# A change to a kernel

A Trainium2 kernel in Tile for eight cores. Each change is traced through the code before it is run; then its result is given, and at the end why.

## The inputs

From the reference program:

~~~python
D_MODEL = 1024
BATCH = 1
SEQ = 1024
DEPTH = 1
DEC_BATCH = 1
DEC_SEQ = 1024
PAST_LEN = 128
N_META = 16
GRID_W = 64
HEAD_DIM = 64
N_Q_HEADS = 8
N_KV_HEADS = 2
ATTN_WIDTH = N_Q_HEADS * HEAD_DIM
KV_WIDTH = N_KV_HEADS * HEAD_DIM
LRU_WIDTH = D_MODEL - ATTN_WIDTH
LRU_BLOCKS = 8
LRU_BLOCK_W = LRU_WIDTH // LRU_BLOCKS
IN_WIDTH = ATTN_WIDTH + 2 * KV_WIDTH + 2 * LRU_WIDTH
CONV_W = 4
CONV_LEFT = 2
LRU_C = 8.0
ROPE_AXIS_DIM = HEAD_DIM // 2
ROPE_THETA = 10000.0
Q_BLOCK = 128
FFN_HIDDEN = -(-8 * D_MODEL // (3 * 256)) * 256
EPS = 1e-6
kernel_name = "hymba_griffin_axial_gqa_encoder"
_drawn_inputs = setup_float32
def setup_float32(seed: int = 0) -> dict:
    key = jax.random.key(0)
    ks = jax.random.split(key, 24)
    f32 = jnp.float32
    nrm = lambda k, shape, scale: scale * jax.random.normal(k, shape, f32)
    gain = lambda k, shape: 1.0 + 0.02 * jax.random.normal(k, shape, f32)
    u = jax.random.uniform(ks[14], (DEPTH, 2, LRU_WIDTH), f32, minval=0.9, maxval=0.999)
    s = u ** (1.0 / LRU_C)
    lru_lam = jnp.log(s) - jnp.log1p(-s)
    return {
        "x_prompt": jax.random.normal(ks[0], (BATCH, SEQ, D_MODEL), f32),
        "x_sample": jax.random.normal(ks[1], (DEC_BATCH, DEC_SEQ, D_MODEL), f32),
        "meta_tokens": nrm(ks[2], (N_META, D_MODEL), 1.0),
        "norm_mix_g": gain(ks[3], (DEPTH, D_MODEL)),
        "w_in": nrm(ks[4], (DEPTH, D_MODEL, IN_WIDTH), D_MODEL ** -0.5),
        "q_norm_g": gain(ks[5], (DEPTH, HEAD_DIM)),
        "k_norm_g": gain(ks[6], (DEPTH, HEAD_DIM)),
        "conv_w": nrm(ks[7], (DEPTH, CONV_W, LRU_WIDTH), CONV_W ** -0.5),
        "conv_b": nrm(ks[8], (DEPTH, LRU_WIDTH), 0.01),
        "lru_w_a": nrm(ks[9], (DEPTH, 2, LRU_BLOCKS, LRU_BLOCK_W, LRU_BLOCK_W), LRU_BLOCK_W ** -0.5),
        "lru_b_a": nrm(ks[10], (DEPTH, 2, LRU_WIDTH), 0.01),
        "lru_w_x": nrm(ks[11], (DEPTH, 2, LRU_BLOCKS, LRU_BLOCK_W, LRU_BLOCK_W), LRU_BLOCK_W ** -0.5),
        "lru_b_x": nrm(ks[12], (DEPTH, 2, LRU_WIDTH), 0.01),
        "lru_lam": lru_lam,
        "attn_out_g": gain(ks[15], (DEPTH, ATTN_WIDTH)),
        "lru_out_g": gain(ks[16], (DEPTH, LRU_WIDTH)),
        "w_out": nrm(ks[17], (DEPTH, D_MODEL, D_MODEL), D_MODEL ** -0.5),
        "norm_ffn_g": gain(ks[18], (DEPTH, D_MODEL)),
        "w_gate_up": nrm(ks[19], (DEPTH, D_MODEL, 2 * FFN_HIDDEN), D_MODEL ** -0.5),
        "w_down": nrm(ks[20], (DEPTH, FFN_HIDDEN, D_MODEL), FFN_HIDDEN ** -0.5),
        "final_norm_g": gain(ks[21], (D_MODEL,)),
    }
def setup_float32(seed=0):
    import zlib
    import numpy as np
    out = dict(_drawn_inputs(seed))
    spreads = {}
    factors = {'q_norm_g': 4.66,
     'k_norm_g': 4.675,
     'lru_b_a': 21.95,
     'lru_b_x': 8.0,
     'attn_out_g': 14.993,
     'lru_out_g': 15.025,
     'norm_ffn_g': 5.18,
     'final_norm_g': 7.489}
    for name, (base, spread) in spreads.items():
        noise = np.random.default_rng([zlib.crc32(name.encode()), seed]).standard_normal(out[name].shape)
        drawn = base * np.exp(spread * noise) if base else spread * noise
        out[name] = __import__('jax').numpy.asarray(drawn.astype(out[name].dtype))
    for name, factor in factors.items():
        out[name] = (out[name] * factor).astype(out[name].dtype)
    return out
def setup_inputs():
    return {k: jnp.asarray(v).astype(jnp.bfloat16) for k, v in setup_float32(0).items()}
~~~

## The kernel

This version passes the check below. Parts that the changes do not touch are left out, as marked.

~~~python
import numpy as np
import concourse.bass as bass
from concourse import mybir
from concourse.libnrt import ArmIdentity
from concourse.replica_groups import get_dma_mask_from_physical
F32 = mybir.dt.float32
BF = mybir.dt.bfloat16
ACT = mybir.ActivationFunctionType
ALU = mybir.AluOpType
AX = mybir.AxisListType
EPS = 1e-6
D = 1024
NE = 24
TT = 256 + NE
GROUPS = [list(range(8))]
NW = 16
NW2 = 6
DEPTH = 3
KVW = 772
def input_shard_spec():
    return {}
def _core_table():
# ... lines 23 to 37 left out
def kernel(tc, ins, outs):
    nc = tc.nc
    V, S, G, T, SY = nc.vector, nc.scalar, nc.gpsimd, nc.tensor, nc.sync
    table = nc.inline_tensor(_core_table(), name="core_table")
    ident_d = nc.inline_tensor(np.eye(128, dtype=np.float32), name="ident_f32")
    TW = 148
# ... lines 44 to 49 left out
    ENG = mybir.EngineType
    es = contextlib.ExitStack()
    with es:
        cst = es.enter_context(tc.sbuf_pool(name="cst", bufs=1))
        wp = es.enter_context(tc.sbuf_pool(name="wp", bufs=1))
        keep = es.enter_context(tc.sbuf_pool(name="keep", bufs=1))
        pp = es.enter_context(tc.psum_pool(name="pp", bufs=1))
        def ps(tag, shape, dt=F32, name="ps"):
            return pp.tile(shape, dt, name=name, tag=tag, bufs={"A": 2, "B": 2, "M": 1, "O": 1, "F": 2}[tag])
        x_sb = keep.tile([128, 3, D], BF, name="x_sb")
        tab = cst.tile([128, TW], F32, name="tab")
        idf = cst.tile([128, 128], F32, name="idf")
        idb = cst.tile([128, 128], BF, name="idb")
        prow0 = cst.tile([8, 128], BF, name="prow0")
        prow1 = cst.tile([44, 128], BF, name="prow1")
        prow2 = cst.tile([16, 128], BF, name="prow2")
        gq = cst.tile([128, 64], BF, name="gq")
        gk = cst.tile([128, 64], BF, name="gk")
# ... lines 68 to 85 left out
        def dep(i, j):
            tc.add_manual_dep(i.ins, j.ins.name, mybir.DependencyInfo(mybir.DependencyClass.Sync, mybir.DependencyReason.DATA), reason="order")
        def wload(name, src, pool=None):
            t = wp.tile([128, 8, 256], BF, name=name, tag="w", bufs=NW) if pool is None else pool.tile([128, 8, 256], BF, name=name, tag="w2", bufs=NW2)
            i = SY.dma_start(out=t[:] if src.shape[1] == 8 else t[:].rearrange("p (k h) n -> p k (h n)", k=2), in_=src)
            wring.append(i)
            if len(wring) > DEPTH:
                dep(i, wring[-1 - DEPTH])
            return t
        win = {}
        def load_win(c):
            win[c] = wload("win%d" % c, ins["w_in"][0, :, c * 256:(c + 1) * 256].rearrange("(k p) n -> p k n", p=128))
# ... lines 98 to 109 left out
        wbd = cst.tile([128, 2, 8, 128], BF, name="wbd")
# ... lines 111 to 122 left out
        def wo_ap(k, half):
            return wo[k // 2][:, (k % 2) * 4 + half * 2:(k % 2) * 4 + half * 2 + 2, :]
        gusrc = ins["w_gate_up"][0].rearrange("(k p) (two n) -> p k two n", p=128, two=2)
        def load_gu(j, tagn="", pool=None):
            return [wload("gu%s%d_%d" % (tagn, j, two), gusrc[:, :, two, j * 256:(j + 1) * 256], pool) for two in range(2)]
        def load_k2(name, src, pool=None):
            return wload(name, src.rearrange("(k p) n -> p k n", p=128), pool)
        wk = es.enter_context(tc.sbuf_pool(name="wk", bufs=1))
        was = contextlib.ExitStack()
        wa = was.enter_context(tc.sbuf_pool(name="wa", bufs=1))
        onesf = cst.tile([128, 128], F32, name="onesf")
        onesb = cst.tile([128, 1], BF, name="onesb")
        mhalf = cst.tile([128, 8], F32, name="mhalf")
        rx = cst.tile([128, 3], F32, name="rx")
        ssx = cst.tile([128, 3], F32, name="ssx")
        warm = cst.tile([128, 1], F32, name="warm")
        gmix = cst.tile([128, 8], F32, name="gmix")
        prm = cst.tile([128, 44], F32, name="prm")
        prm2 = cst.tile([128, 16], F32, name="prm2")
        gffn, gao, glo = prm2[:, 0:8], prm2[:, 8:12], prm2[:, 12:16]
        hba = cst.tile([128, 16], F32, name="hba")
        sh = cst.tile([128, 8], F32, name="sh")
        s64 = cst.tile([128, 8], F32, name="s64")
        dcv = cst.tile([128, 16, 128], BF, name="dcv")
        CK = cst.tile([128, 64], F32, name="CK")
        SK = cst.tile([128, 64], F32, name="SK")
        CQ = cst.tile([128, 64], F32, name="CQ")
        SQ = cst.tile([128, 64], F32, name="SQ")
        kv_mine = keep.tile([128, KVW], BF, name="kv_mine")
        kv_all = keep.tile([128, 8, KVW], BF, name="kv_all", tag="kv")
        kT_m = keep.tile([128, 2, 16], BF, name="kT_m")
        V_m = keep.tile([16, 2, 65], BF, name="V_m")
        xT = keep.tile([128, 8, TT], BF, name="xT", tag="xT")
        qT = [keep.tile([128, 8, 128], BF, name="qT%d" % s) for s in range(2)]
        yg = keep.tile([128, 2, 4, 128], BF, name="yg")
        oT = keep.tile([128, 4, 2, 128], BF, name="oT")
        h = keep.tile([128, 2, D], F32, name="h")
        krot = wa.tile([128, 6, 128], BF, name="krot")
        junk = wk.tile([128, D], BF, name="junk")
        slab = [wa.tile([128, 4, 150], BF, name="slab%d" % s) for s in range(2)]
        ext = wa.tile([128, 4, NE], BF, name="ext")
        gl = wk.tile([128, 4, 256], BF, name="gl")
        glg = wk.tile([128, 4, 256], BF, name="glg")
        kraw = wa.tile([128, 3, 2, 64], F32, name="kraw")
        Rb = wa.tile([128, TT], F32, name="Rb")
        is0, not0, not7 = tab[:, 128:129], tab[:, 129:130], tab[:, 130:131]
        ssa = cst.tile([128, 2, 2], F32, name="ssa")
        ra = cst.tile([128, 2], F32, name="ra")
        rl = cst.tile([128, 2], F32, name="rl")
        ssh = cst.tile([128, 2, 2], F32, name="ssh")
        rf = cst.tile([128, 2], F32, name="rf")
        ssf = cst.tile([128, 2, 2], F32, name="ssf")
        rfin = cst.tile([128, 2], F32, name="rfin")
        G.memset(krot[:, :, 64:65], 1.0)
        G.memset(kv_mine[:, 512:KVW], 1.0)
        G.memset(V_m[:], 1.0)
        for s in range(2):
            G.memset(slab[s][:, :, 0:2], 0.0)
        def rsqrt(out, ss, scale, n):
            V.tensor_scalar(out=out, in0=ss, scalar1=scale, scalar2=EPS, op0=ALU.mult, op1=ALU.add)
            G.tensor_tensor(out=out, in0=out, in1=mhalf[:, 0:n], op=ALU.pow)
        epsb = cst.tile([128, 1], F32, name="epsb")
        def rsqrt2(out, ss, scale):
            S.activation(out=out, in_=ss, func=ACT.Sqrt, scale=scale, bias=epsb[:])
            V.reciprocal(out=out, in_=out)
        def swapped(ap, hh):
            return ap.rearrange("p (x h i) -> p x h i", h=2, i=16)[:, :, hh, :]
        es.enter_context(tc.manual_schedule(engines={ENG.PE, ENG.Activation, ENG.DVE}))
        V.memset(onesf[:], 1.0)
        V.memset(onesb[:], 1.0)
        V.memset(mhalf[:], -0.5)
        V.memset(ssx[:], 1024.0)
        V.memset(epsb[:], EPS)
        V.memset(kraw[:, 2, :, :], 1.0)
        V.memset(glg[:], 0.0)
        S.activation(out=warm[:], in_=onesf[:, 0:1], func=ACT.Sqrt)
        for o, ap in late:
            S.dma_start(out=o, in_=ap)
        def pe_warm(n, tag="O", src=None):
            pw = ps(tag, [128, 512], name="pw")
            for _ in range(n):
                r = glg[:, 0:2, :] if src is None else src
                T.matmul(pw[:], lhsT=r.rearrange("p a b -> p (a b)")[:, 0:128] if src is None else idb[:], rhs=r, start=True, stop=True, skip_group_check=True)
        pe_warm(5)
        V.tensor_copy(out=idb[:], in_=idf[:])
        def xtr(s):
            n = 128 if s < 2 else NE
            pt = ps("A", [128, 8, 128], BF, name="xtp")
            for k in range(8):
                T.transpose(pt[:, k, 0:n], x_sb[0:n, s, k * 128:(k + 1) * 128], idb[0:n, 0:n])
            return pt
        def xev(s, pt):
            n = 128 if s < 2 else NE
            V.tensor_tensor(out=xT[:, :, s * 128:s * 128 + n], in0=pt[:, :, 0:n],
                            in1=gmix[:].unsqueeze(2).to_broadcast([128, 8, n]), op=ALU.mult)
        def xsq(s):
            n = 128 if s < 2 else NE
            S.activation(out=junk[0:n, :], in_=x_sb[0:n, s, :], func=ACT.Square, accum_out=ssx[0:n, s:s + 1])
        p0 = ps("M", [128, 8], BF, name="p0")
        T.transpose(p0[:, 0:8], prow0[:], idb[0:8, 0:8])
        V.tensor_copy(out=gmix[:], in_=p0[:, 0:8])
        def pkm(s):
            n = 128 if s < 2 else NE
            pk = ps("B" if s < 2 else "F", [128, 256], name="pk")
            for k in range(8):
                T.matmul(pk[0:n, :], lhsT=xT[:, k, s * 128:s * 128 + n], rhs=win[2][:, k, :], start=(k == 0), stop=(k == 7))
            return pk
        def kev(s, pk):
            n = 128 if s < 2 else NE
            m = 128 if s < 2 else 16
            V.tensor_scalar(out=kraw[0:n, s, :, :], in0=pk[0:n, 0:128].rearrange("p (v d) -> p v d", v=2), scalar1=rx[0:n, s:s + 1], scalar2=None, op0=ALU.mult)
            vdst = kv_mine[:, 512 + s * 130:642 + s * 130].rearrange("p (v d) -> p v d", v=2)[:, :, 0:64] if s < 2 else V_m[:, :, 0:64]
            S.activation(out=vdst, in_=pk[0:m, 128:256].rearrange("p (v d) -> p v d", v=2), func=ACT.Copy, scale=rx[0:m, s:s + 1])
        lam = prm[:, 36:44]
        e1 = wa.tile([128, 8], F32, name="e1")
        e2 = wa.tile([128, 8], F32, name="e2")
        pt0 = xtr(0)
        pt1 = xtr(1)
        p1 = ps("M", [128, 44], BF, name="p1")
        T.transpose(p1[:], prow1[:], idb[0:44, 0:44])
        xsq(0)
        xsq(1)
        S.activation(out=rx[:, 0:2], in_=ssx[:, 0:2], func=ACT.Sqrt, scale=1.0 / D, bias=epsb[:])
        xsq(2)
        S.activation(out=rx[:, 2:3], in_=ssx[:, 2:3], func=ACT.Sqrt, scale=1.0 / D, bias=epsb[:])
        xev(0, pt0)
        V.tensor_copy(out=prm[:], in_=p1[:])
        V.scalar_tensor_tensor(out=e1[:], in0=lam, scalar=-1.0, in1=lam, op0=ALU.mult, op1=ALU.max)
        pe_warm(1)
        pk0 = pkm(0)
        pt2 = xtr(2)
        xev(1, pt1)
        V.reciprocal(out=rx[:, 0:2], in_=rx[:, 0:2])
        pk1 = pkm(1)
        def rtab(g, C_, S_):
            V.tensor_tensor(out=C_, in0=tab[:, 0:64], in1=g[:], op=ALU.mult)
            for hh in range(2):
                V.tensor_tensor(out=swapped(S_, hh), in0=swapped(tab[:, 64:128], hh), in1=swapped(g[:], 1 - hh), op=ALU.mult)
        rtab(gk, CK[:], SK[:])
        kev(0, pk0)
        xev(2, pt2)
        pk2 = pkm(2)
        for a in range(8):
            S.activation(out=dcv[:, a, :], in_=idb[:], func=ACT.Copy, scale=prm[:, a:a + 1])
        kev(1, pk1)
        V.reciprocal(out=rx[:, 2:3], in_=rx[:, 2:3])
        QS = [{}, {}]
        def q_proj(s):
            pq = ps("F", [128, 512], name="pq")
            for c in range(2):
                for k in range(8):
                    T.matmul(pq[:, c * 256:(c + 1) * 256], lhsT=xT[:, k, s * 128:(s + 1) * 128], rhs=win[c][:, k, :], start=(k == 0 and c == 0), stop=(k == 7), skip_group_check=True)
            if s:
                qc = wa.tile([128, 8, 64], F32, name="qc", tag="qs", bufs=5)
            t1 = wa.tile([128, 8, 64], F32, name="qt1_%d" % s, tag="qs", bufs=5)
            t2 = wa.tile([128, 8, 64], F32, name="qt2_%d" % s, tag="qs", bufs=5)
            qn = wa.tile([128, 8, 64], F32, name="qn%d" % s, tag="qs", bufs=5)
            qrot = wa.tile([128, 8, 128], BF, name="qrot%d" % s, tag="qrot")
            qss = wa.tile([128, 8], F32, name="qss%d" % s)
            G.memset(qrot[:, :, 64:65], 0.0)
            p8 = pq[:].rearrange("p (h d) -> p h d", h=8)
            QS[s] = (t1, t2, qn, qrot, qss, qc[:] if s else p8)
            def square():
                if s:
                    S.activation(out=qc[:], in_=p8, func=ACT.Copy, scale=rx[:, 1:2])
                    S.activation(out=t1[:], in_=qc[:], func=ACT.Square)
                else:
                    S.activation(out=t1[:], in_=p8, func=ACT.Square, scale=rx[:, s:s + 1])
            return square
        def q_stat(s):
            t1, t2, qn, qrot, qss, p8 = QS[s]
            V.tensor_reduce(out=qss[:], in_=t1[:], axis=AX.X, op=ALU.add)
            if s == 0:
                rsqrt2(qss[:], qss[:], 1.0 / 64)
            else:
                rsqrt(qss[:], qss[:], 1.0 / 64, 8)
            if s == 0:
                V.tensor_scalar(out=qss[:], in0=qss[:], scalar1=rx[:, s:s + 1], scalar2=None, op0=ALU.mult)
        def q_norm(s):
            t1, t2, qn, qrot, qss, p8 = QS[s]
            (G if s else V).tensor_tensor(out=qn[:], in0=p8, in1=qss[:].unsqueeze(2).to_broadcast([128, 8, 64]), op=ALU.mult)
        def q_rope(s, E, E2, between=lambda: None):
            t1, t2, qn, qrot, qss, p8 = QS[s]
            q4 = qn[:].rearrange("p h (a e i) -> p h a e i", a=2, e=2)
            t4 = t2[:].rearrange("p h (a e i) -> p h a e i", a=2, e=2)
            s4 = SQ[:].rearrange("p (a e i) -> p a e i", a=2, e=2)
            E2.tensor_tensor(out=t1[:], in0=qn[:], in1=CQ[:].unsqueeze(1).to_broadcast([128, 8, 64]), op=ALU.mult)
            for hh in range(2):
                E.tensor_tensor(out=t4[:, :, :, hh, :], in0=q4[:, :, :, 1 - hh, :], in1=s4[:, :, hh, :].unsqueeze(1).to_broadcast([128, 8, 2, 16]), op=ALU.mult)
            between()
            E.tensor_tensor(out=t1[:], in0=t1[:], in1=t2[:], op=ALU.add)
            E.tensor_copy(out=qrot[:, :, 0:64], in_=t1[:])
            E.tensor_tensor(out=qrot[:, :, 65:128], in0=t1[:, :, 0:63], in1=qrot[:, :, 0:63], op=ALU.subtract)
        def q_tr(s, tag="M"):
            qrot = QS[s][3]
            pqt = ps(tag, [128, 8, 128], BF, name="pqt")
            for hd in range(8):
                T.transpose(pqt[:, hd, :], qrot[:, hd, :], idb[:])
            if s:
                return lambda: V.tensor_copy(out=qT[s][:], in_=pqt[:])
            V.tensor_copy(out=qT[s][:], in_=pqt[:])
        qsq = q_proj(0)
        def plm(c):
            pl = ps("A", [128, TT], name="pl")
            for k in range(8):
                T.matmul(pl[:], lhsT=win[3 + c // 2][:, k, (c % 2) * 128:(c % 2) * 128 + 128], rhs=xT[:, k, :], start=(k == 0), stop=(k == 7))
            return pl
        def lev(c, pl):
            for s in range(2):
                V.tensor_tensor(out=slab[s][:, c, 21:149], in0=pl[:, s * 128:s * 128 + 128], in1=Rb[:, s * 128:s * 128 + 128], op=ALU.mult)
                if s == 0:
                    V.tensor_tensor(out=ext[:, c, :], in0=pl[:, 256:TT], in1=Rb[:, 256:TT], op=ALU.mult)
        GX = []
        def pgm(c):
            pg = ps("B", [128, 256], name="pg")
            for k in range(8):
                T.matmul(pg[:], lhsT=win[5 + c // 2][:, k, (c % 2) * 128:(c % 2) * 128 + 128], rhs=xT[:, k, 0:256], start=(k == 0), stop=(k == 7))
            def ev():
                gr = wk.tile([128, 256], F32, name="gr%d" % c, tag="mu", bufs=2)
                gx = wa.tile([128, 256], BF, name="gx%d" % c, tag="gx", bufs=4)
                S.copy(out=gr[:], in_=pg[:])
                G.tensor_tensor(out=gx[:], in0=gr[:], in1=Rb[:, 0:256], op=ALU.mult)
                GX.append(gx)
            return ev
        kf = kraw[:].rearrange("p s v d -> p (s v d)")
        ksq = wa.tile([128, 384], F32, name="ksq", tag="qs", bufs=5)
        kt1 = wa.tile([128, 384], F32, name="kt1", tag="qs", bufs=5)
        kt2 = ksq
        kss = wa.tile([128, 6], F32, name="kss")
        diag = wa.tile([128, TT], F32, name="diag")
        def kchain(lo, hi):
# ... lines 354 to 362 left out
            if lo == 0:
# ... lines 364 to 367 left out
                V.reciprocal(out=kss[:, lo:hi], in_=kss[:, lo:hi])
            yield
            V.tensor_tensor(out=krot[:, lo:hi, 0:64], in0=t3, in1=kss[:, lo:hi].unsqueeze(2).to_broadcast([128, g, 64]), op=ALU.mult)
            V.tensor_copy(out=krot[:, lo:hi, 65:128], in_=krot[:, lo:hi, 0:63])
# ... lines 372 to 378 left out
        for i in range(3):
            n = 128 if i < 2 else NE
            V.tensor_scalar(out=diag[:, i * 128:i * 128 + n], in0=idf[:, 0:n], scalar1=rx[:, i:i + 1], scalar2=None, op0=ALU.mult)
        pkt = ps("O", [128, 4, 128], BF, name="pkt")
        for a in range(4):
            T.transpose(pkt[:, a, :], krot[:, a, :], idb[:])
        kdone = V.tensor_copy(out=kv_mine[:, 0:512], in_=pkt[:].rearrange("p a t -> p (a t)"))
        dep(wbis[0], kdone)
        with tc.collective(replica_groups=GROUPS, shared_outs=[kv_all[:]], sems=1) as cc:
            i0 = cc.remote_dma_broadcast_einops(kv_all[:], kv_mine[:], remote_sem=cc.sems[0], repeat="R p f -> S p R f")
            cc.wait_inc(cc.sems[0], i0, acquire=[kv_all[:]])
        prb = ps("M", [128, TT], name="prb")
        T.matmul(prb[:], lhsT=onesf[:], rhs=diag[:], start=True, stop=True)
        S.copy(out=Rb[:], in_=prb[:])
# ... lines 393 to 403 left out
        def mid():
            lev(0, pl0)
            evs.append(pgm(0))
            pl23.append(plm(2))
            lev(1, pl1)
            pl23.append(plm(3))
# ... lines 410 to 413 left out
        emt = wa.tile([128, 4, 2], BF, name="emt")
        epv = wa.tile([128, 4, 6], BF, name="epv")
        V.tensor_scalar(out=emt[:], in0=ext[:, :, 14:16], scalar1=is0, scalar2=None, op0=ALU.mult)
        V.tensor_scalar(out=epv[:, :, 0:4], in0=ext[:, :, 18:22], scalar1=not0, scalar2=None, op0=ALU.mult)
        def slab_rest(s, E):
            E.tensor_copy(out=slab[s][:, :, 2:18], in_=ext[:, :, 0:16])
            E.tensor_copy(out=slab[s][:, :, 18:19], in_=ext[:, :, 16 + s:17 + s])
            E.tensor_tensor(out=slab[s][:, :, 19:21], in0=epv[:, :, 2 * s:2 * s + 2], in1=emt[:], op=ALU.add)
            E.tensor_scalar(out=slab[s][:, :, 149:150], in0=ext[:, :, 22 + s:23 + s], scalar1=not7, scalar2=None, op0=ALU.mult)
# ... lines 423 to 427 left out
        def kmeta():
            pkm2 = ps("M", [128, 2, 16], BF, name="pkm")
            for a in range(2):
                T.transpose(pkm2[:, a, :], krot[0:16, 4 + a, :], idb[0:16, 0:16])
            V.tensor_copy(out=kT_m[:], in_=pkm2[:])
        L = [{}, {}]
        def flat(t):
            return t[:].rearrange("p c t -> p (c t)")
        def lru_alloc(s):
            w = wa if s == 0 else wk
            L[s].update(
                cc=w.tile([128, 4, 147], BF, name="cc%d" % s),
                tr=(wk.tile([128, 4, 147], F32, name="tr_f", tag="hf", bufs=2), wk.tile([128, 4, 128], F32, name="tr_b", tag="hb", bufs=2)),
                ti=(w.tile([128, 4, 147], BF, name="ti_f%d" % s), w.tile([128, 4, 128], BF, name="ti_b%d" % s)),
                sumt=w.tile([128, 8], F32, name="sumt%d" % s), msum=w.tile([128, 4], F32, name="msum%d" % s),
                a=(w.tile([128, 4, 147], F32, name="a_f%d" % s), w.tile([128, 4, 129], F32, name="a_b%d" % s)),
                u=(w.tile([128, 4, 147], BF, name="u_f%d" % s), w.tile([128, 4, 129], BF, name="u_b%d" % s)),
                pay=w.tile([128, 16], F32, name="pay%d" % s),
                ta=w.tile([128, 2, 4, 9], F32, name="ta%d" % s), tu=w.tile([128, 2, 4, 9], F32, name="tu%d" % s),
                recv=keep.tile([128, 8, 16], F32, name="recv%d" % s))
            G.memset(L[s]["ta"][:], 0.0)
            G.memset(L[s]["tu"][:], 0.0)
        def conv(s, cp, later=False, tag="F"):
            pc = ps(tag, [128, 2, 147], name="pc")
            for ci in range(2):
                c = cp * 2 + ci
                for j in range(4):
                    T.matmul(pc[:, ci, :], lhsT=dcv[:, j * 4 + c, :], rhs=slab[s][:, c, j:j + 147], start=(j == 0), stop=(j == 3), skip_group_check=True)
            def ev():
                for ci in range(2):
                    c = cp * 2 + ci
                    if s == 0:
                        S.activation(out=L[s]["cc"][:, c, :], in_=pc[:, ci, :], func=ACT.Identity, bias=prm[:, 16 + c:17 + c])
                    else:
                        V.tensor_scalar(out=L[s]["cc"][:, c, :], in0=pc[:, ci, :], scalar1=prm[:, 16 + c:17 + c], scalar2=None, op0=ALU.add)
# ... lines 463 to 465 left out
        def gates(s, c, d, tag="F"):
            X = L[s]
            n, o = ((147, 0), (128, 19))[d]
            pgt = ps(tag, [128, 2, 147], name="pgt")
            for gi in range(2):
                T.matmul(pgt[:, gi, 0:n], lhsT=wbd[:, gi, d * 4 + c, :], rhs=X["cc"][:, c, o:147], start=True, stop=True, skip_group_check=True)
            for gi in range(2):
                bias = hba[:, gi * 8 + d * 4 + c:gi * 8 + d * 4 + c + 1]
                dst = (X["tr"], X["ti"])[gi][d][:, c, :]
                kw = dict(accum_out=X["sumt"][:, 4 * d + c:4 * d + c + 1]) if gi == 0 else {}
                S.activation(out=dst, in_=pgt[:, gi, 0:n], func=ACT.Tanh, bias=bias, scale=0.5, **kw)
        def lru_a(s, d):
            X = L[s]
            n = (147, 128)[d]
            for c in range(4):
                S.activation(out=X["a"][d][:, c, 0:n], in_=X["tr"][d][:, c, :], func=ACT.Exp, bias=sh[:, 4 * d + c:4 * d + c + 1], scale=sh[:, 4 * d + c:4 * d + c + 1])
        def lru_ac(s, d, c):
            X = L[s]
            n = (147, 128)[d]
            S.activation(out=X["a"][d][:, c, 0:n], in_=X["tr"][d][:, c, :], func=ACT.Exp, bias=sh[:, 4 * d + c:4 * d + c + 1], scale=sh[:, 4 * d + c:4 * d + c + 1])
        def lru_sum(s):
            X = L[s]
            V.tensor_reduce(out=X["msum"][:], in_=X["tr"][0][:, :, 0:19], axis=AX.X, op=ALU.add)
            V.tensor_tensor(out=X["sumt"][:, 0:4], in0=X["sumt"][:, 0:4], in1=X["msum"][:], op=ALU.subtract)
            V.tensor_tensor(out=X["sumt"][:], in0=X["sumt"][:], in1=sh[:], op=ALU.mult)
            V.tensor_tensor(out=X["sumt"][:], in0=X["sumt"][:], in1=s64[:], op=ALU.add)
            S.activation(out=X["pay"][:, 0:8], in_=X["sumt"][:], func=ACT.Exp)
        def lru_ti(s, d):
            X = L[s]
            n = (147, 128)[d]
            if s == 0:
                G.tensor_scalar(out=X["ti"][d][:], in0=X["ti"][d][:], scalar1=1.0, scalar2=None, op0=ALU.add)
                G.tensor_tensor(out=X["ti"][d][:], in0=X["ti"][d][:], in1=X["cc"][:, :, 147 - n:147], op=ALU.mult)
                return
            V.tensor_scalar(out=X["ti"][d][:], in0=X["ti"][d][:], scalar1=1.0, scalar2=None, op0=ALU.add)
            V.tensor_tensor(out=X["ti"][d][:], in0=X["ti"][d][:], in1=X["cc"][:, :, 147 - n:147], op=ALU.mult)
        def lru_om_a(s, d):
            X = L[s]
            n = (147, 128)[d]
            a = X["a"][d]
            om = wk.tile([128, 4, 147], F32, name="om", tag="om", bufs=2)
            V.scalar_tensor_tensor(out=om[:, :, 0:n], in0=a[:, :, 0:n], scalar=-1.0, in1=a[:, :, 0:n], op0=ALU.mult, op1=ALU.mult)
            V.tensor_scalar(out=om[:, :, 0:n], in0=om[:, :, 0:n], scalar1=1.0, scalar2=0.0, op0=ALU.add, op1=ALU.max)
            return om
        def lru_om_b(s, d, om):
            n = (147, 128)[d]
            mu = wk.tile([128, 4, 147], BF, name="mu", tag="mu", bufs=2)
            S.activation(out=mu[:, :, 0:n], in_=om[:, :, 0:n], func=ACT.Sqrt)
            L[s]["mu%d" % d] = mu
        def lru_scan(s, d):
            X = L[s]
# ... lines 517 to 524 left out
            if d == 0:
                V.memset(u[:, :, 18:19], 0.0)
                h_f = wk.tile([128, 4, 147], F32, name="h_f", tag="hf", bufs=2)
# ... lines 528 to 530 left out
            else:
                G.memset(u[:, :, 128:129], 0.0)
                h_b = wk.tile([128, 4, 129], F32, name="h_b", tag="hb", bufs=2)
                V.tensor_tensor_scan(flat(h_b)[:, ::-1], flat(a)[:, ::-1], flat(u)[:, ::-1], 0.0, ALU.mult, ALU.add)
                V.tensor_copy(out=X["pay"][:, 12:16], in_=h_b[:, :, 0])
        def lru_send(s):
            X = L[s]
            with tc.collective(replica_groups=GROUPS, shared_outs=[X["recv"][:]], sems=1) as cc:
                i0 = cc.remote_dma_broadcast_einops(X["recv"][:], X["pay"][:], remote_sem=cc.sems[0], repeat="R p f -> S p R f")
                cc.wait_inc(cc.sems[0], i0, acquire=[X["recv"][:]])
        def lru_fold(s):
            X = L[s]
            ta, tu = X["ta"], X["tu"]
            tf = wk.tile([128, 2, 4, 9], F32, name="tf%d" % s)
            rv = X["recv"][:].rearrange("p r (w d c) -> p r w d c", w=2, d=2)
            for d in range(2):
                for w, dst in ((0, ta), (1, tu)):
                    src = rv[:, :, w, d, :] if d == 0 else rv[:, ::-1, w, d, :]
                    V.tensor_copy(out=dst[:, d, :, 1:9], in_=src.rearrange("p r c -> p c r"))
            V.tensor_tensor_scan(tf[:].rearrange("p d c j -> p (d c j)"), ta[:].rearrange("p d c j -> p (d c j)"), tu[:].rearrange("p d c j -> p (d c j)"), 0.0, ALU.mult, ALU.add)
            sel = wk.tile([128, 2, 4, 8], F32, name="sel%d" % s)
            V.tensor_tensor(out=sel[:], in0=tf[:, :, :, 0:8], in1=tab[:, 132:148].rearrange("p (d j) -> p d j", d=2).unsqueeze(2).to_broadcast([128, 2, 4, 8]), op=ALU.mult)
            cy = wk.tile([128, 2, 4], F32, name="cy%d" % s)
            V.tensor_reduce(out=cy[:], in_=sel[:], axis=AX.X, op=ALU.add)
            V.tensor_copy(out=X["u"][0][:, :, 18], in_=cy[:, 0, :])
            V.tensor_copy(out=X["u"][1][:, :, 128], in_=cy[:, 1, :])
        def lru_scan2(s, d):
            X = L[s]
            a, u = X["a"][d], X["u"][d]
            g = wk.tile([128, 4, (147, 129)[d]], BF, name="g_%d%d" % (d, s), tag="g_%d" % d)
            sl = slice(None) if d == 0 else slice(None, None, -1)
            V.tensor_tensor_scan(flat(g)[:, sl], flat(a)[:, sl], flat(u)[:, sl], 0.0, ALU.mult, ALU.add)
            X["g%d" % d] = g
        def lru_y(s):
            X = L[s]
            g_f, g_b = X["g0"], X["g1"]
            y = wk.tile([128, 4, 128], BF, name="y%d" % s, tag="y")
            ts = slice(s * 128, s * 128 + 128)
            V.tensor_tensor(out=g_b[:, :, 0:128], in0=g_f[:, :, 19:147], in1=g_b[:, :, 0:128], op=ALU.add)
            V.tensor_tensor(out=y[:], in0=g_b[:, :, 0:128], in1=gl[:, :, ts], op=ALU.mult)
            V.tensor_tensor(out=yg[:, s], in0=g_b[:, :, 0:128], in1=glg[:, :, ts], op=ALU.mult)
            V.tensor_tensor(out=y[:], in0=y[:], in1=y[:], op=ALU.mult)
            X["y"] = y
        def lru_rl(s):
            pss = ps("M", [128, 1], name="pss")
            for c in range(4):
                T.matmul(pss[:], lhsT=L[s]["y"][:, c, :], rhs=onesb[:], start=(c == 0), stop=(c == 3))
            V.tensor_scalar(out=rl[:, s:s + 1], in0=pss[:], scalar1=0.25 / 512, scalar2=EPS, op0=ALU.mult, op1=ALU.add)
            G.tensor_tensor(out=rl[:, s:s + 1], in0=rl[:, s:s + 1], in1=mhalf[:, 0:1], op=ALU.pow)
            G.tensor_scalar(out=rl[:, s:s + 1], in0=rl[:, s:s + 1], scalar1=0.5, scalar2=None, op0=ALU.mult)
        AT = [{}, {}]
        def att_alloc(s):
            AT[s] = dict(mx=wk.tile([128, 8, 2], F32, name="mx%d" % s), mxm=wk.tile([128, 8], F32, name="mxm%d" % s),
                         mz=wk.tile([128, 8, 65], BF, name="mz%d" % s), onat=wk.tile([128, 512], BF, name="onat", tag="onat"))
            G.memset(AT[s]["mz"][:], 0.0)
        def att_meta(s):
            pm = ps("M", [128, 8, 16], name="pmeta")
            for hd in range(8):
                T.matmul(pm[:, hd, :], lhsT=qT[s][:, hd, :], rhs=kT_m[:, hd // 4, :], start=(hd == 0), stop=True, skip_group_check=True)
            return lambda: V.tensor_reduce(out=AT[s]["mxm"][:], in_=pm[:], axis=AX.X, op=ALU.max, negate=True)
        def att_nat(s, hd, half):
            kc = (s * 2 + hd // 4) * 128
            pn = ps("A", [128, 512], name="pn")
            T.matmul(pn[:], lhsT=qT[s][:, hd, :], rhs=kv_all[:, half * 4:half * 4 + 4, kc:kc + 128], start=True, stop=True)
            return lambda: V.tensor_reduce(out=AT[s]["mx"][:, hd, half:half + 1], in_=pn[:], axis=AX.X, op=ALU.max, negate=True)
        def att_mz(s, v):
            att_mz_a(s, v)()
        def att_mz_a(s, v):
            X = AT[s]
            hs = slice(4 * v, 4 * v + 4)
            V.tensor_tensor(out=X["mx"][:, hs, 0], in0=X["mx"][:, hs, 0], in1=X["mx"][:, hs, 1], op=ALU.min)
            V.tensor_tensor(out=X["mz"][:, hs, 64], in0=X["mx"][:, hs, 0], in1=X["mxm"][:, hs], op=ALU.min)
            def fin():
                pmt = ps("M", [65, 4, 128], name="pmt")
                for hd in range(4):
                    T.matmul(pmt[:, hd, :], lhsT=X["mz"][:, 4 * v + hd, :], rhs=idb[:], start=(hd == 0), stop=True, skip_group_check=True)
                S.copy(out=qT[s][64:65, hs, :], in_=pmt[64:65, :, :])
            return fin
        def att_st(s, v, t):
            X = AT[s]
            kc = (s * 2 + v) * 128
            n = 128 if t else 16
            pst = ps("B", [128, 512], name="pst")
            lk = kv_all[:, t - 1, kc:kc + 128] if t else kT_m[:, v, :]
            T.matmul(pst[0:n, :], lhsT=lk, rhs=qT[s][:, 4 * v:4 * v + 4, :].rearrange("p h t -> p (h t)"), start=True, stop=True)
            pT = wk.tile([128, 512], BF, name="pT", tag="pT", bufs=4)
            S.activation(out=pT[0:n, :], in_=pst[0:n, :], func=ACT.Exp, scale=0.125)
            return pT
        def att_pv(s, v, t, pT):
            n = 128 if t else 16
            vc = 512 + (s * 2 + v) * 65
            vv = kv_all[:, t - 1, vc:vc + 65] if t else V_m[:, v, :]
            if t == 0:
                AT[s][v] = ps("O", [128, 4, 65], name="po")
            for hd in range(4):
                T.matmul(AT[s][v][:, hd, :], lhsT=pT[0:n, hd * 128:(hd + 1) * 128], rhs=vv, start=(t == 0 and hd == 0), stop=(t == 8), skip_group_check=True)
        def att_o(s, v):
            X = AT[s]
            po = X[v]
            rs = wk.tile([128, 4], F32, name="rs", tag="rs", bufs=2)
            V.reciprocal(out=rs[:], in_=po[:, :, 64])
            V.tensor_tensor(out=X["onat"][:, v * 256:(v + 1) * 256].rearrange("p (h d) -> p h d", h=4), in0=po[:, :, 0:64], in1=rs[:].unsqueeze(2).to_broadcast([128, 4, 64]), op=ALU.mult)
        def att_tr(s, v):
            onat = AT[s]["onat"]
            vs = slice(v * 256, v * 256 + 256)
            S.activation(out=junk[:, vs], in_=onat[:, vs], func=ACT.Square, accum_out=ssa[:, s, v:v + 1])
            pot = ps("M", [128, 2, 128], BF, name="pot")
            for k in range(2):
                T.transpose(pot[:, k, :], onat[:, (2 * v + k) * 128:(2 * v + k + 1) * 128], idb[:])
            V.tensor_tensor(out=oT[:, 2 * v:2 * v + 2, s, :], in0=pot[:], in1=gao[:, 2 * v:2 * v + 2].unsqueeze(2).to_broadcast([128, 2, 128]), op=ALU.mult)
        def att_ra(s):
            V.tensor_tensor(out=ra[:, s:s + 1], in0=ssa[:, s, 0:1], in1=ssa[:, s, 1:2], op=ALU.add)
            rsqrt(ra[:, s:s + 1], ra[:, s:s + 1], 1.0 / 512, 1)
        def wo_mm(s, part, half):
            hs = slice(half * 512, half * 512 + 512)
            po = ps(("AF", "AB")[s][part], [128, 512], name="p_o")
            for k in range(4):
                T.matmul(po[:], lhsT=yg[:, s, k, :] if part else oT[:, k, s, :], rhs=wo_ap(4 * part + k, half), start=(k == 0), stop=(k == 3))
            def fin():
                V.scalar_tensor_tensor(out=h[:, s, hs], in0=po[:], scalar=(rl if part else ra)[:, s:s + 1], in1=(h if part == s else x_sb)[:, s, hs], op0=ALU.mult, op1=ALU.add)
                if part == s:
                    S.activation(out=junk[:, hs], in_=h[:, s, hs], func=ACT.Square, accum_out=ssh[:, s, half:half + 1])
            return fin
        def ffn_in_a(s):
            V.tensor_tensor(out=rf[:, s:s + 1], in0=ssh[:, s, 0:1], in1=ssh[:, s, 1:2], op=ALU.add)
            rsqrt(rf[:, s:s + 1], rf[:, s:s + 1], 1.0 / D, 1)
        def ffn_in_b(s):
            x2 = wk.tile([128, D], BF, name="x2", tag="x2")
            pt = ps("M", [128, 8, 128], BF, name="x2p")
            for hf in range(2):
                V.tensor_scalar(out=x2[:, hf * 512:hf * 512 + 512], in0=h[:, s, hf * 512:hf * 512 + 512], scalar1=rf[:, s:s + 1], scalar2=None, op0=ALU.mult)
                for k in range(4 * hf, 4 * hf + 4):
                    T.transpose(pt[:, k, :], x2[:, k * 128:(k + 1) * 128], idb[:])
            for hf in range(2):
                V.tensor_tensor(out=x2T[:, s, 4 * hf:4 * hf + 4], in0=pt[:, 4 * hf:4 * hf + 4, :], in1=gffn[:, 4 * hf:4 * hf + 4].unsqueeze(2).to_broadcast([128, 4, 128]), op=ALU.mult)
        def nstep(pend, nat, s):
            if pend:
                pend.pop(0)()
            if nat:
                pend.append(att_nat(s, *nat.pop(0)))
        lru_alloc(0)
        lru_alloc(1)
        att_alloc(0)
        att_alloc(1)
        q_tr(0)
        nat = [(hd, hf) for hd in range(8) for hf in range(2)]
        evs[0]()
        ev1 = pgm(1)
        conv(0, 0)
        conv(0, 1)
        ev1()
        pend = [att_nat(0, *nat.pop(0)), att_nat(0, *nat.pop(0))]
        V.tensor_scalar(out=hba[:], in0=prm[:, 20:36], scalar1=0.5, scalar2=None, op0=ALU.mult)
        V.tensor_scalar(out=e2[:], in0=lam, scalar1=-1.0, scalar2=0.0, op0=ALU.mult, op1=ALU.max)
        V.tensor_tensor(out=e1[:], in0=e1[:], in1=e2[:], op=ALU.add)
        V.tensor_scalar(out=sh[:], in0=e1[:], scalar1=-4.0, scalar2=None, op0=ALU.mult)
        V.tensor_scalar(out=s64[:], in0=sh[:], scalar1=128.0, scalar2=None, op0=ALU.mult)
        next(kmc)
        def gt(i):
            gates(0, i % 4, i // 4)
        def ns(n=1):
            for _ in range(n):
                nstep(pend, nat, 0)
        gt(0)
        gt(1)
        ev = pgm(2)
        ns()
        for _ in kmc:
            pass
        gt(2)
        ev()
        ns()
        ev = pgm(3)
        gt(3)
        ev()
        ns()
        kmeta()
        gt(4)
        ns()
        fm = att_meta(0)
        ns()
        gt(5)
        ns()
        gt(6)
        ns(2)
# ... lines 716 to 727 left out
        ns()
        p2 = ps("M", [128, 16], BF, name="p2")
        T.transpose(p2[:], prow2[:], idb[0:16, 0:16])
        V.tensor_copy(out=prm2[:], in_=p2[:])
# ... lines 732 to 743 left out
        for c in range(4):
            G.tensor_scalar(out=glg[:, c, :], in0=gl[:, c, :], scalar1=glo[:, c:c + 1], scalar2=None, op0=ALU.mult)
        cv1()
        def att_loop(s, v, hook, wait=None):
            pts = {}
            for t in range(9):
                pts[t] = att_st(s, v, t)
                if t >= 2:
                    att_pv(s, v, t - 2, pts.pop(t - 2))
                hook(t)
                yield
            att_pv(s, v, 7, pts.pop(7))
            att_pv(s, v, 8, pts.pop(8))
        def hook0(t):
            if t == 2:
                while pend:
                    ns()
                mz1.append(att_mz_a(0, 1))
                q_stat(1)
            if t == 4:
                mz1.pop()()
                cv()
                q_norm(1)
                q_rope(1, G, G)
# ... lines 768 to 771 left out
        att_o(0, 0)
        lru_scan2(0, 0)
        lru_scan2(0, 1)
        WO = []
        def hook1(t):
            if t == 4:
                att_tr(0, 0)
                lru_y(0)
# ... lines 780 to 789 left out
        WO = [wo_mm(0, 0, 0), wo_mm(0, 0, 1)]
# ... lines 791 to 795 left out
        gates(1, 1, 0, "B")
        pe_warm(2, "F", gl[:, 0:2, :])
        x2T = keep.tile([128, 2, 8, 128], BF, name="x2T", tag="xT")
        ffn_in_b(0)
# ... lines 800 to 805 left out
        actT = [keep.tile([128, 22, 128], BF, name="actT0", tag="actT")]
        def gu_group(s, j, pf, i, two, w):
            for k in range(8):
                T.matmul(pf[:, i, two, :], lhsT=w[two][:, k, i * 128:i * 128 + 128], rhs=x2T[:, s, k, :], start=(k == 0), stop=(k == 7), skip_group_check=True)
        def gu_fin(s, j, pf, pool):
            th = pool.tile([128, 2, 128], F32, name="th", tag="th", bufs=2)
            tg = pool.tile([128, 2, 128], F32, name="tg", tag="tg", bufs=2)
            S.activation(out=th[:], in_=pf[:, :, 0, :], func=ACT.Tanh, scale=0.5)
            def fin():
                V.scalar_tensor_tensor(out=tg[:], in0=th[:], scalar=1.0, in1=pf[:, :, 0, :], op0=ALU.add, op1=ALU.mult)
                V.tensor_tensor(out=actT[s][:, 2 * j:2 * j + 2, :], in0=tg[:], in1=pf[:, :, 1, :], op=ALU.mult)
            return fin
        def filler():
            s = 1
            order = [(hd, hf) for hd in range(8) for hf in range(2)]
            fm = att_meta(s)
            fs = [att_nat(s, *order.pop(0)), att_nat(s, *order.pop(0))]
            om = {}
            yield
            fm()
            seq = [(0, 1), (1, 1), (2, 1), (3, 1)]
            for i in range(8):
                nstep(fs, order, s)
                if seq:
                    c, d = seq.pop(0)
                    gates(s, c, d, "B")
                else:
                    for c in (0, 1):
                        lru_ac(s, (i - 4) // 2, 2 * ((i - 4) % 2) + c)
                if i == 7:
                    mzb = att_mz_a(s, 0)
                yield
            lru_ti(s, 0)
            mzb()
            yield
            om[0] = lru_om_a(s, 0)
            yield
            def hk0(t):
                if t == 0:
                    lru_ti(s, 1)
                else:
                    nstep(fs, order, s)
            yield from att_loop(s, 0, hk0)
            while fs:
                nstep(fs, order, s)
            mzb = att_mz_a(s, 1)
            om[1] = lru_om_a(s, 1)
            lru_sum(s)
            yield
            mzb()
            lru_om_b(s, 0, om[0])
            lru_om_b(s, 1, om[1])
            spare.extend("AA")
            yield
            att_o(s, 0)
            yield
            yield
            yield
            yield
            yield
            def hk1(t):
                if t == 1:
                    lru_scan(s, 0)
                if t == 3:
                    lru_scan(s, 1)
                    lru_send(s)
                if t == 5:
                    att_tr(s, 0)
                if t == 7:
                    lru_fold(s)
                if t == 8:
                    lru_scan2(s, 0)
            yield from att_loop(s, 1, hk1)
            att_o(s, 1)
            yield
            lru_scan2(s, 1)
            yield
            att_tr(s, 1)
            att_ra(s)
            lru_y(s)
            yield
            yield
            yield
            a = wo_mm(s, 0, 0)
            yield
            a()
            a = wo_mm(s, 0, 1)
            yield
            a()
            lru_rl(s)
            yield
            a = wo_mm(s, 1, 0)
            yield
            a()
            a = wo_mm(s, 1, 1)
            yield
            a()
            yield
            ffn_in_a(s)
            yield
            yield
            yield
            ffn_in_b(s)
            yield
        fl, spare = filler(), []
        gfs = []
        for j in range(11):
            pf = ps(spare.pop() if spare else "F", [128, 2, 2, 128], name="pf")
            for i in range(2):
                for two in range(2):
                    gu_group(0, j, pf, i, two, gu[j])
                    if i + two == 2:
                        gfs.append(gu_fin(0, j, pf, wk))
                    next(fl, None)
                    if (i, two) == (0, 1) and gfs:
                        gfs.pop(0)()
        gfs.pop(0)()
        def down(s, pool, gfin, between=lambda: None):
            pd = [ps("A", [128, 512], name="pd") for _ in range(2)]
            for q in range(22):
                i = q if s == 0 else f1order[q // 2] * 2 + q % 2
                for half in range(2):
                    T.matmul(pd[half][:], lhsT=actT[s][:, i, :], rhs=dn[i // 2][:, (i % 2) * 4 + half * 2:(i % 2) * 4 + half * 2 + 2, :], start=(q == 0), stop=(q == 21))
                if q % 2 == 1:
                    between()
            return pd
        gfin = wp2.tile([128, D], BF, name="gfin")
        SY.dma_start(out=gfin[:], in_=ins["final_norm_g"][:].partition_broadcast(128))
        dpool = es.enter_context(tc.tile_pool(name="yd", bufs=1, space=bass.MemoryType.DRAM))
        arms = {a.logical: a for a in (ArmIdentity(k, n=128) for k in range(128))}
        def fin_math(s, pd):
            hh = [slice(half * 512, half * 512 + 512) for half in range(2)]
            for half in range(2):
                V.scalar_tensor_tensor(out=h[:, s, hh[half]], in0=pd[half][:], scalar=0.5, in1=h[:, s, hh[half]], op0=ALU.mult, op1=ALU.add)
                S.activation(out=junk[:, hh[half]], in_=h[:, s, hh[half]], func=ACT.Square, accum_out=ssf[:, s, half:half + 1])
            V.tensor_tensor(out=h[:, s, hh[0]], in0=h[:, s, hh[0]], in1=gfin[:, hh[0]], op=ALU.mult)
            V.tensor_tensor(out=rfin[:, s:s + 1], in0=ssf[:, s, 0:1], in1=ssf[:, s, 1:2], op=ALU.add)
            rsqrt(rfin[:, s:s + 1], rfin[:, s:s + 1], 1.0 / D, 1)
            V.tensor_tensor(out=h[:, s, hh[1]], in0=h[:, s, hh[1]], in1=gfin[:, hh[1]], op=ALU.mult)
            ym[s] = wp2.tile([128, D], BF, name="ym%d" % s, tag="ym", bufs=2)
            V.tensor_scalar(out=ym[s][:], in0=h[:, s, :], scalar1=rfin[:, s:s + 1], scalar2=None, op0=ALU.mult)
        def fin_send(s):
            yd = dpool.tile([1024, D], BF, name="yd%d" % s, addr_space="Local")
            with tc.collective(replica_groups=GROUPS, shared_outs=[yd[:]], sems=1, alternate_barrier_sems=True) as cc:
# ... lines 950 to 962 left out
        def tail():
            s = 1
            LW = 768
            pd = [ps("A", [128, 512], name="pd1"), ps("A", [128, 256], name="pd1"), ps("B", [128, 256], name="pd1")]
            cols = [slice(0, 512), slice(512, 768), slice(768, 1024)]
            pay = [wp2.tile([128, 512], BF, name="pay_0"), wp2.tile([128, 256], BF, name="pay_1"), wp2.tile([128, 258], BF, name="pay_2")]
            own = wp2.tile([128, D], BF, name="ym1", tag="ym", bufs=2)
            hg = [h[:, s, 0:512], wk.tile([128, 256], F32, name="hg1", tag="om", bufs=2)[:]]
            hr = wk.tile([128, 256], F32, name="hg2", tag="om", bufs=2)
            ss3 = wk.tile([128, 4], F32, name="ss3")
            left = keep.tile([128, 7, LW], BF, name="got0", tag="kv")
            right = wp.tile([128, 7, 258], BF, name="got2", tag="w", bufs=NW)
            def send(part, dst, cs=slice(None)):
                with tc.collective(replica_groups=GROUPS, shared_outs=[dst[:, :, cs]], sems=1, alternate_barrier_sems=True) as cc:
                    for arm in tc.SwitchCoreId([ENG.Pool], n=128):
                        r = arm.logical % 8
                        root = arms[arm.logical - r]
                        if r:
                            cc.remote_dma(dst[:, r - 1, cs], pay[part][:], remote_sem=cc.sems[0], pid=root.pa.pnc, routing_id=root.pa.rid,
                                          dma_engine_mask=get_dma_mask_from_physical(arm.pa.phys, root.pa.phys))
                        else:
                            cc.wait_entry_barrier(synchronizes=[dst[:, :, cs]])
                            inc = sum(bin(get_dma_mask_from_physical(arms[arm.logical + q].pa.phys, arm.pa.phys)).count("1") for q in range(1, 8))
                            cc.wait_inc(cc.sems[0], inc, acquire=[dst[:, :, cs]])
            def mm(p, q):
                i = f1order[q // 2] * 2 + q % 2
                o = (i % 2) * 1024
                T.matmul(pd[p][:], lhsT=actT[s][:, i, :], rhs=dn[i // 2][:].rearrange("p a b -> p (a b)")[:, o + cols[p].start:o + cols[p].stop], start=(q == 0), stop=(q == 21))
            def resid(p):
                V.scalar_tensor_tensor(out=h[:, s, cols[p]], in0=pd[p][:], scalar=0.5, in1=h[:, s, cols[p]], op0=ALU.mult, op1=ALU.add)
                S.activation(out=junk[:, cols[p]], in_=h[:, s, cols[p]], func=ACT.Square, accum_out=ss3[:, p:p + 1])
# ... lines 994 to 1016 left out
            with tc.If(pid == 0):
                o3 = outs[s][0, 128:1024, :].rearrange("(r p) d -> p r d", p=128)
                S.dma_start(out=outs[s][0, 0:128, :], in_=own[:])
                rr = wp2.tile([128, 8], F32, name="rr")
# ... lines 1021 to 1030 left out
        actT.append(keep.tile([128, 22, 128], BF, name="actT1", tag="actT"))
        gus = {j: gu[j] for j in range(11)}
        gkv = keep.tile([128, 3, 8, 256], BF, name="gkv", tag="kv")
# ... lines 1034 to 1045 left out
        for jj in range(11):
            j = f1order[jj]
            pf = ps("BF"[jj % 2], [128, 2, 2, 128], name="pf1")
            for i in range(2):
                for two in range(2):
# ... lines 1051 to 1057 left out
~~~

## The check

Each version is built for the chip and then run in the instruction-level simulator with its race detector on. The run must end, and the outputs must be finite and agree with the reference within bounds. A version can fail by a data race, a semaphore race, a deadlock, NaN or inf, wrong values, a read of memory that it has not written, or a refusal by the build. The simulator fills memory that was never written with NaN and refuses most reads of bytes that still belong to an earlier tile. Tile gives a tile its slot at its first write; tiles of one tag take their slots in the order in which the code first writes them, while other ready work may be reordered; a deadlock over slots is found when the kernel is built.

## Change 1, to the kernel above

~~~diff
--- before.py
+++ after.py
@@ -189,12 +189,12 @@
             return ap.rearrange("p (x h i) -> p x h i", h=2, i=16)[:, :, hh, :]
         es.enter_context(tc.manual_schedule(engines={ENG.PE, ENG.Activation, ENG.DVE}))
         V.memset(onesf[:], 1.0)
+        V.memset(glg[:], 0.0)
         V.memset(onesb[:], 1.0)
         V.memset(mhalf[:], -0.5)
         V.memset(ssx[:], 1024.0)
         V.memset(epsb[:], EPS)
         V.memset(kraw[:, 2, :, :], 1.0)
-        V.memset(glg[:], 0.0)
         S.activation(out=warm[:], in_=onesf[:, 0:1], func=ACT.Sqrt)
         for o, ap in late:
             S.dma_start(out=o, in_=ap)
@@ -203,7 +203,7 @@
             for _ in range(n):
                 r = glg[:, 0:2, :] if src is None else src
                 T.matmul(pw[:], lhsT=r.rearrange("p a b -> p (a b)")[:, 0:128] if src is None else idb[:], rhs=r, start=True, stop=True, skip_group_check=True)
-        pe_warm(5)
+        pe_warm(6)
         V.tensor_copy(out=idb[:], in_=idf[:])
         def xtr(s):
             n = 128 if s < 2 else NE
@@ -248,7 +248,6 @@
         xev(0, pt0)
         V.tensor_copy(out=prm[:], in_=p1[:])
         V.scalar_tensor_tensor(out=e1[:], in0=lam, scalar=-1.0, in1=lam, op0=ALU.mult, op1=ALU.max)
-        pe_warm(1)
         pk0 = pkm(0)
         pt2 = xtr(2)
         xev(1, pt1)
@@ -643,7 +642,7 @@
             rsqrt(ra[:, s:s + 1], ra[:, s:s + 1], 1.0 / 512, 1)
         def wo_mm(s, part, half):
             hs = slice(half * 512, half * 512 + 512)
-            po = ps(("AF", "AB")[s][part], [128, 512], name="p_o")
+            po = ps(("AF", "BB")[s][part], [128, 512], name="p_o")
             for k in range(4):
                 T.matmul(po[:], lhsT=yg[:, s, k, :] if part else oT[:, k, s, :], rhs=wo_ap(4 * part + k, half), start=(k == 0), stop=(k == 3))
             def fin():
@@ -874,9 +873,12 @@
                 if t == 7:
                     lru_fold(s)
                 if t == 8:
-                    lru_scan2(s, 0)
+                    spare.extend("AA")
             yield from att_loop(s, 1, hk1)
             att_o(s, 1)
+            yield
+            lru_scan2(s, 0)
+            yield
             yield
             lru_scan2(s, 1)
             yield
~~~

### Trace

1. Hunks in order.
   - `V.memset(glg[:], 0.0)` moves to second place on the DVE stream.
   - `pe_warm(5)` becomes `pe_warm(6)`, and the later `pe_warm(1)` goes (PSUM tag O, one bank).
   - `wo_mm` for s=1, part 0, moves from tag A to tag B.
   - At t == 8 of `hk1`, `lru_scan2(s, 0)` gives way to `spare.extend("AA")`.
   - After `att_o(s, 1)`, `lru_scan2(s, 0)` and two yields are inserted.

2. Warm-up. The only reader of `glg` here is the matmul in `pe_warm`, with `r = glg[:, 0:2, :]`. The memset is still traced before it, and Tile tracks that dependency. `V.memset(onesf[:], 1.0)` still precedes the Sqrt on `warm`. Every warm matmul has start=True and stop=True into `pw`, which nobody reads. Removing the later tile takes one O allocation away; the next printed O tile is `pkt`, which then follows the first `pw`. No consumer used the removed matmul as a wait. Closed.

3. The yields have to be counted, because `next(fl, None)` runs 11*2*2 = 44 times. New filler:
   - first yield 1; the eight-trip loop reaches 9; `mzb` 10; `om[0]` 11;
   - `att_loop(s, 0)` 20; `lru_sum` 21; first `spare.extend` 22; `att_o(s, 0)` and its five yields 27;
   - `att_loop(s, 1)` 36; then 37, `lru_scan2(s, 0)` 38, 39, `lru_scan2(s, 1)` 40;
   - `lru_y` 41, then 42 and 43; `wo_mm(s,0,0)` 44, `wo_mm(s,0,1)` 45, `lru_rl` 46;
   - `wo_mm(s,1,0)` 47, `wo_mm(s,1,1)` 48, last fin 49, `ffn_in_a` 50, then 51 and 52, `ffn_in_b` 53.

4. Does the filler get cut off, leaving `x2T[:, 1]` unwritten? The old count puts `ffn_in_b` at call 51, already past 44, so the remaining steps are driven elsewhere. `down` has `between()` on odd q, 11 calls, which would give 55. That covers 53 if it advances once per call, but the call sits in left-out lines. The printed lines show no cut-off at 53.

5. Tag A. The first extend is in call 22, trip j=5, so j=6 and j=7 pop A. The second is in call 36, the last call of j=8, so j=9 and j=10 pop A.
   - `att_nat` for s=1 has drained by then (`while fs`).
   - The fin of j is appended at (1,1) and popped at (0,1) of j+1, so the fins of 6 and 7 precede the first write of 9 and 10.
   - The fin of j=10 is `gfs.pop(0)()` after the loop, before the two `pd` tiles of `down` take A.
   
   Their matmuls wait on DVE work that is earlier in DVE order and needs only finished PE work. No cycle.

6. Would `wo_mm(s,0,1)`, call 45, fall inside `down` while `pd` holds both A slots? Under the driver of step 4 it does. On tag A that would close a cycle; the new `("AF", "BB")` puts it on B.

7. Tag B then. Its last `att_st` tiles are consumed by `att_pv(s, v, 8, ...)` in call 37, and `gates(..., "B")` ended by call 5. Each `p_o` is read by `a()` at the start of the next call, before the next `wo_mm`. So at most one is live of two slots. The later `pf1` tiles on "BF" come after the last fin at 49. The [128, 512] F32 tile is 2048 bytes, one bank. The Trainium skill limits a matmul output to one bank, and here the group starts with k == 0 alone in it.

8. Moved scan. `lru_fold` at t == 7 still writes `u[:, :, 18]` before `lru_scan2(s, 0)`. Tile `g_01` has tag g_0; the previous holder was last read in `lru_y(0)`, long before. `lru_y(1)` reads `g0` and `g1` in call 41, after both scans (38 and 40). `yg[:, 1]` is written there and read from call 47. DVE is manually scheduled, so trace order is its order, and Tile supplies the waits.

9. Weights. `wo_ap` tiles are held two calls longer. If `down` is the driver, wo[0] and wo[1] end after q = 1 and wo[2] and wo[3] after q = 7. Could a dn tile need such a slot earlier? Four wo tiles plus eleven dn tiles is 15 of NW = 16, so dn need not wait on wo by count. The load order is in left-out lines; the printed counts show no cycle.

10. Order of residuals: part 0 fins (45, 46) write `h[:, 1]` from `x_sb`, part 1 fins (48, 49) add to `h`, and `ra` (41) and `rl` (46) precede their readers. `ffn_in_a` at 50 follows both `ssh` writes.

11. Weighing. No fault is found. The riskiest new access is the part 0 output projection beside `down`, closed by the "BB" tag and the fin before the next allocation. The leftover risk is the unseen driver of the filler and the weight-load order. The forecast is a pass.

Verdict before the run: it passes the check (chance of passing: 84 in 100).

### Result

The version passed the check.

## Why change 1 passed

A near version deadlocked:

~~~text
concourse.bass_interp.DeadlockException: Deadlock detected!
Tile dn8_1182 (needed by I-1183, InstDMACopy from kernel.py::90) is waiting for a slot of tag 'w' of pool 'wp' (bufs=16); all of that tag's slots are held by dn0_1166, dn1_1168, dn2_1170, dn3_1172, dn4_1174, dn5_1176, dn6_1178, dn7_1180, gu10_0_1162, gu10_1_1164, gu9_0_1158, gu9_1_1160, wo0_476, wo1_478, wo2_480, wo3_482.
Tile p_o_1948 (needed by I-1949, InstMatmult from kernel.py::647) is waiting for a slot of tag 'A' of pool 'pp' (bufs=2); all of that tag's slots are held by pd_1941, pd_1942.
If the tiles on a line above must be live at the same time, raise bufs= for their tag or give some of them another tag.
[cut]
~~~

From that version to this one:

~~~diff
--- before.py
+++ after.py
@@ -643,5 +643,5 @@
         def wo_mm(s, part, half):
             hs = slice(half * 512, half * 512 + 512)
-            po = ps(("AF", "AB")[s][part], [128, 512], name="p_o")
+            po = ps(("AF", "BB")[s][part], [128, 512], name="p_o")
             for k in range(4):
                 T.matmul(po[:], lhsT=yg[:, s, k, :] if part else oT[:, k, s, :], rhs=wo_ap(4 * part + k, half), start=(k == 0), stop=(k == 3))
~~~

The place that could most easily have broken is the s=1, part 0 output projection, which the two added yields push back from calls 42 and 43 of the filler to 44 and 45. The loop over j makes 11·2·2 = 44 calls, so `wo_mm(s, 0, 1)` is now traced inside `down`, after both `pd` tiles hold tag A (bufs 2).

The near version kept "AB" there, and its message reads: p_o_1948 waits for tag A, held by pd_1941 and pd_1942. The ids fit: after the two pd tiles come four matmuls (q = 0 and 1, two halves), then one fin instruction, then p_o at 1948 with matmul I-1949. PE is under `manual_schedule`, so the rest of `down`, without which pd cannot be read out and let go, stands behind that matmul. The code and the message give the rule: an instruction must not wait on a slot whose release needs work that comes later on its own in-order engine.

`po = ps(("AF", "BB")[s][part], ...)` moves it to B, whose last `att_st` tile is read by its Exp in call 36, and each p_o is read by `a()` before the next is made. The dn8 line is likely a consequence: wo0 to wo3 stay held because their matmuls are stuck. Why gu9 and gu10 were still held is not shown.

On a chip. No chip run of this version is shown, and a pass in the simulator leaves that open.

The trace in hindsight. Step 6 decided it: call 45 inside `down` would close a cycle on tag A, and the near version's message names exactly that pair. The main line holds, but two side claims are wrong. Step 7 says that the last `att_st` tiles of tag B are consumed by `att_pv` in call 37; the B tile `pst` is read by the Exp inside `att_st`, in call 36, and `att_pv` reads the SBUF tile `pT`, not `pst`, so tag B is free one call earlier. Recounted: the calls run to 53, against 44 in the loop plus 11 from `between()`, 55 in all. Step 9's 4 + 11 = 15 leaves out gu9 and gu10, four tiles that the message shows in the same tag beside the wo tiles. Its conclusion that dn need not wait on wo by count is therefore wrong: eight dn, four gu and four wo tiles fill all 16 slots while dn8 waits. Step 4's driver was assumed, one filler call per `between()`; the left-out lines were not printed, but the near version's ids, with four matmuls between pd and p_o, support it. The pass settles the doubts over that driver and the weight-load order, as far as the build and simulator go.

To carry over. When yields are added to a generator that interleaves PE work, recount which call each PSUM allocation lands in, and check that the slots of its tag are not all held by tiles whose last matmul comes later on the same manually scheduled engine.
